# A change to a kernel

A Trainium2 kernel in raw Bass. Each change is traced through the code before it is run; then its result is given, and at the end why.

## The inputs

From the reference program:

~~~python
D_MODEL = 2048
BATCH = 1
SEQ = 256
DEPTH = 1
MLSTM_HEADS = 8
MLSTM_QK_DIM = D_MODEL // 16
MLSTM_V_DIM = D_MODEL // 8
MLSTM_QK_WIDTH = MLSTM_HEADS * MLSTM_QK_DIM
MLSTM_WIDTH = MLSTM_HEADS * MLSTM_V_DIM
CHUNK = 128
CONV_WIDTH = D_MODEL
CONV_K = 3
D_FF = ((8 * D_MODEL // 3 + 255) // 256) * 256
EPS = 1e-6
IN_SIZES = (MLSTM_QK_WIDTH, MLSTM_QK_WIDTH, MLSTM_WIDTH, MLSTM_WIDTH,
            MLSTM_HEADS, MLSTM_HEADS,
            CONV_WIDTH, CONV_WIDTH, CONV_WIDTH,
            D_MODEL, D_MODEL)
IN_WIDTH = sum(IN_SIZES)
kernel_name = "hybrid_mlstm_shortconv_gated_block"
_drawn_inputs = setup_inputs
def setup_inputs(seed: int = 0) -> dict:
    key = jax.random.key(seed)
    ks = jax.random.split(key, 16)
    f32 = jnp.float32
    nrm = lambda k, shape, scale: (jax.random.normal(k, shape, f32) * scale).astype(f32)
    x = jax.random.normal(ks[0], (BATCH, SEQ, D_MODEL), f32)
    norm_mix = 1.0 + nrm(ks[1], (DEPTH, D_MODEL), 0.02)
    w_in = nrm(ks[2], (DEPTH, D_MODEL, IN_WIDTH), D_MODEL ** -0.5)
    b_igate = nrm(ks[3], (DEPTH, MLSTM_HEADS), 0.1)
    b_fgate = (jnp.linspace(3.0, 6.0, MLSTM_HEADS, dtype=f32)[None, :]
               + nrm(ks[4], (DEPTH, MLSTM_HEADS), 0.1))
    conv_w = nrm(ks[5], (DEPTH, CONV_K, CONV_WIDTH), CONV_K ** -0.5)
    mh_norm = 1.0 + nrm(ks[6], (DEPTH, MLSTM_WIDTH), 0.02)
    w_branch_a = nrm(ks[7], (DEPTH, MLSTM_WIDTH, D_MODEL), MLSTM_WIDTH ** -0.5)
    w_branch_b = nrm(ks[8], (DEPTH, CONV_WIDTH, D_MODEL), CONV_WIDTH ** -0.5)
    w_out = nrm(ks[9], (DEPTH, D_MODEL, D_MODEL), D_MODEL ** -0.5)
    norm_ffn = 1.0 + nrm(ks[10], (DEPTH, D_MODEL), 0.02)
    w_gate = nrm(ks[11], (DEPTH, D_MODEL, D_FF), D_MODEL ** -0.5)
    w_up = nrm(ks[12], (DEPTH, D_MODEL, D_FF), D_MODEL ** -0.5)
    w_down = nrm(ks[13], (DEPTH, D_FF, D_MODEL), D_FF ** -0.5)
    norm_final = 1.0 + nrm(ks[14], (D_MODEL,), 0.02)
    return {"x": x, "norm_mix": norm_mix, "w_in": w_in, "b_igate": b_igate, "b_fgate": b_fgate,
            "conv_w": conv_w, "mh_norm": mh_norm, "w_branch_a": w_branch_a,
            "w_branch_b": w_branch_b, "w_out": w_out, "norm_ffn": norm_ffn,
            "w_gate": w_gate, "w_up": w_up, "w_down": w_down, "norm_final": norm_final}
def setup_inputs(seed=0):
    import zlib
    import numpy as np
    out = dict(_drawn_inputs(seed))
    spreads = {}
    factors = {'b_igate': 64.0, 'mh_norm': 8.0, 'norm_ffn': 4.4, 'norm_final': 7.775}
    for name, (base, spread) in spreads.items():
        noise = np.random.default_rng([zlib.crc32(name.encode()), seed]).standard_normal(out[name].shape)
        drawn = base * np.exp(spread * noise) if base else spread * noise
        out[name] = __import__('jax').numpy.asarray(drawn.astype(out[name].dtype))
    for name, factor in factors.items():
        out[name] = (out[name] * factor).astype(out[name].dtype)
    return out
~~~

## The kernel

This version passes the check below. Parts that the changes do not touch are left out, as marked.

~~~python
from contextlib import ExitStack
import numpy as np
import concourse.bass as bass
from concourse import mybir
ALU = mybir.AluOpType
ACT = mybir.ActivationFunctionType
AX = mybir.AxisListType
F32 = mybir.dt.float32
F32R = mybir.dt.float32r
P = 128
COLS = 512
RAW_SLOTS = 4
SPLIT_SLOTS = 2
KB = 4
MASKED = -1e30
STEPS = "ssSsSsSs"
# ... lines 17 to 22 stand in the diff
def pair_banks(odd):
    main, other = (0, 4) if odd else (4, 0)
    names = ("P2", "Q5", "Q3", "Q4")
    others = ("P1", "P6", "P7", "FREE")
    return {n: main + k for k, n in enumerate(names)} | {n: other + k for k, n in enumerate(others)}
def starts(turn):
    return isinstance(turn, int) and turn == 0
class Chunk:
    def __init__(self, at, turn=0, stride=0):
        self.at, self.turn, self.stride = at, turn, stride
    def count(self, more):
        return self.at + more + self.turn * self.stride
    def landed(self, other=0):
        return 16 * ((self.at - other) // RAW_SLOTS + 1) + self.turn * (16 * self.stride // RAW_SLOTS)
    def next(self):
        return Chunk(self.at + 1, self.turn, self.stride)
    @property
    def raw(self):
        return self.at % RAW_SLOTS
    @property
    def split(self):
        return self.at % SPLIT_SLOTS
def hybrid_block(nc, x, norm_mix, w_in, b_igate, b_fgate, conv_w, mh_norm, w_branch_a, w_branch_b,
                 w_out, norm_ffn, w_gate, w_up, w_down, norm_final, out):
    _, SEQ, D = x.shape
    H = b_igate.shape[1]
    DK, DV = D // 16, D // 8
    CHUNK = 128
    RT = SEQ // P
    KC = D // P
    F = w_gate.shape[2]
    FC = F // P
    NB = D // COLS
    FB = F // COLS
    TAPS = conv_w.shape[1]
# ... lines 58 to 60 left out
    C_QK, C_V, C_O = 0, 2 * H * DK, 2 * H * DK + H * DV
# ... lines 62 to 65 left out
    BC = KC // KB
    G_QK = 0
    G_V = G_QK + 4 * BC
    G_CONV = G_V + 4 * BC
# ... lines 70 to 75 left out
    A_V, A_CONV = 4, 8
# ... lines 77 to 86 left out
    w_in_k, w_a_k, w_b_k, w_out_k = by_k(w_in), by_k(w_branch_a), by_k(w_branch_b), by_k(w_out)
    w_gate_k, w_up_k, w_down_k = by_k(w_gate), by_k(w_up), by_k(w_down)
    with ExitStack() as ctx:
        BASE = -(-nc.sbuf_base // 64) * 64
        CH = KB * COLS * 4
        AT = KC * SEQ * 4
        RING = BASE
        R1 = RING + (RAW_SLOTS + 2 * SPLIT_SLOTS) * CH
        R2 = R1 + 2 * AT
        R3 = R2 + 2 * AT
        Z = R3 + 2 * AT
        def at(name, shape, dt, offset):
            return nc.alloc_sbuf_tensor_at(name, shape, dt, offset=offset)
        w_raw = at("w_raw", [P, RAW_SLOTS, CH // 4], F32, RING)
        w_hi = at("w_hi", [P, SPLIT_SLOTS, CH // 4], F32R, RING + RAW_SLOTS * CH)
        w_lo = at("w_lo", [P, SPLIT_SLOTS, CH // 4], F32R, RING + (RAW_SLOTS + SPLIT_SLOTS) * CH)
        xT_hi, xT_lo = at("xT_hi", [P, KC, SEQ], F32R, R1), at("xT_lo", [P, KC, SEQ], F32R, R1 + AT)
# ... lines 104 to 106 left out
        wg = at("wg", [P, KC, P], F32R, R2 + AT)
        qk = at("qk", [P, RT, 2 * H * DK], F32, R3)
# ... lines 109 to 118 left out
        HALF_CH = 3 * COLS * 4
# ... lines 120 to 124 left out
        t_raw = at("t_raw", [P, 3, COLS], F32, s + 2 * HALF_CH)
# ... lines 126 to 131 left out
        VX = RT * H * (DV + 1) * 4
        vx = at("vx", [P, RT, H, DV + 1], F32, Z)
# ... lines 134 to 140 left out
        diag = at("diag", [P, RT, P], F32, s)
        r_row = at("r_row", [P, SEQ], F32, s + 1024)
        ones_p = at("ones_p", [P, P], F32, s + 2048)
# ... lines 144 to 149 left out
        r_a, r_lf, r_t, r_b, r_M, r_bM, r_negM = (row(n, k) for k, n in enumerate(
            ["r_a", "r_lf", "r_t", "r_b", "r_M", "r_bM", "r_negM"]))
        r_emc, r_wk, r_int = row("r_emc", 7), row("r_wk", 8, 1), at("r_int", [H, 1, P], F32, s + 8704)
        neg = at("neg", [64, RT, P], F32R, s + 1024 * 2)
        sel = [at(f"sel{b}", [64, RT, P], F32R, s + 1024 * b) for b in range(2)]
# ... lines 155 to 160 stand in the diff
        merged = at("merged", [P, RT, COLS], F32, Z + 2 * AT + 8192)
        f_raw[1] = at("f_raw1", [P, KB, SEQ], F32, Z + 2 * AT + 8192)
        f_raw[3] = at("f_raw3", [P, KB, SEQ], F32, Z + 2 * AT)
        form_raw1 = at("form_raw1", [P, 12, P], F32, Z)
        a_hi, a_lo = at("a_hi", [P, 2, 2, SEQ], F32R, R3), at("a_lo", [P, 2, 2, SEQ], F32R, R3 + AT)
        ND = len(DOWN_S)
# ... lines 167 to 176 left out
        ident = at("ident", [P, P], F32, s)
# ... lines 178 to 180 left out
        cols = at("cols", [P, 6, H], F32, s + 1920)
        head_cols = at("head_cols", [P, 2, 6], F32, s + 2112)
        gate_bias = at("gate_bias", [H, 2], F32, s + 2176)
        half = at("half", [P, 2 * H], F32, s + 2208)
# ... lines 185 to 188 left out
        r_x = at("r_x", [P, 2, RT], F32, s + 2464)
        den = at("den", [P, 4], F32, s + 2496)
        sums = at("sums", [P, RT], F32, s + 2528)
        pick = at("pick", [64, H], F32, s + 2560)
# ... lines 193 to 195 left out
        V_MIX, V_MH, V_FN, V_TAP = 0, KC, 2 * KC, 3 * KC
        ps = ctx.enter_context(nc.psum_tensor("ps", [P, 8, COLS], F32))
        def sem(name):
            return ctx.enter_context(nc.semaphore(name))
        raw_landed = [sem(f"raw_landed{n}") for n in range(RAW_SLOTS)]
        half_landed, half_hi = sem("half_landed"), sem("half_hi")
        hi_split, lo_split = sem("hi_split"), sem("lo_split")
        hi_used, lo_used = sem("hi_used"), sem("lo_used")
        act_out, dve_out = sem("act_out"), sem("dve_out")
# ... lines 205 to 207 left out
        setup, setup2 = sem("setup"), sem("setup2")
        x_squared, x_mean, x_rstd, diag_done = sem("x_squared"), sem("x_mean"), sem("x_rstd"), sem("diag_done")
        vec_turned, vec_ready = sem("vec_turned"), sem("vec_ready")
        x_turned, x_hi_done, x_lo_done = sem("x_turned"), sem("x_hi_done"), sem("x_lo_done")
        gw_hi, gw_lo, gates_done = sem("gw_hi"), sem("gw_lo"), sem("gates_done")
        neg_hi, neg_lo = sem("neg_hi"), sem("neg_lo")
        rows_dve, rows_act = sem("rows_dve"), sem("rows_act")
        cols_turned, cols_ready = sem("cols_turned"), sem("cols_ready")
# ... lines 216 to 230 left out
        t_step, t_hi_done, t_lo_done = sem("t_step"), sem("t_hi_done"), sem("t_lo_done")
# ... lines 232 to 235 left out
        silu_done = sem("silu_done")
# ... lines 237 to 243 stand in the diff
        block = ctx.enter_context(nc.Block())
        GRP_HM, GRP_M, GRP_F = 0, NB, 2 * NB
        HI_HM, HI_M = 0, NB * KB
        S_TURNS = STEPS.count("S")
        S_BEFORE = [STEPS[:j].count("S") for j in range(2 * BC)]
        T_STEPS = 3
        FORM_STEPS = (0, 5, 10)
# ... lines 251 to 256 stand in the diff
        def down_chunk(c):
            return Chunk(G_DOWN + c)
# ... lines 259 to 265 stand in the diff
            d = DOWN_S.index(c % DN)
            return down_chunk(c // DN * DN + DOWN_S[d - 1] if d else DN * (c // DN - 1) + D_LAST)
        def units(half):
            w = w_hi if half == 0 else w_lo
            return w[:].rearrange("p s (u n) -> p s u n", u=4)
        @block.sync
        def _(sp):
            def load(chunk, source):
                if not (isinstance(chunk.turn, int) and chunk.count(0) < RAW_SLOTS):
                    sp.wait_ge(lo_split, chunk.count(1 - RAW_SLOTS))
                dst = w_raw[:, chunk.raw, :]
# ... lines 277 to 279 left out
            def load_block(at_chunk, turn, stride, w, col):
                for q in range(BC):
                    load(Chunk(at_chunk + q, turn, stride), w[:, q * KB:(q + 1) * KB, bass.ds(col, COLS)])
# ... lines 283 to 303 left out
            sp.dma_start(wg_raw[:], w_in_k[:, :, C_GATES:C_GATES + 2 * H]).then_inc(small_landed[1], 16)
# ... lines 305 to 314 stand in the diff
            with sp.Fori(0, NB) as i:
                load_block(G_O, i, BC, w_in_k, C_O + i * COLS)
# ... lines 317 to 433 left out
        def _(act):
            copy = lambda o, i, **kw: nc.scalar.activation(o, i, ACT.Copy, **kw)
            def split(chunk, landed=None):
                if landed is None:
                    act.wait_ge(raw_landed[chunk.raw], chunk.landed(2 * FB * BC if chunk.at >= G_DOWN else 0))
                else:
                    act.wait_ge(*landed)
                if not (isinstance(chunk.turn, int) and chunk.count(0) < SPLIT_SLOTS):
                    act.wait_ge(hi_used, chunk.count(1 - SPLIT_SLOTS))
                    act.wait_ge(lo_split, chunk.count(1 - SPLIT_SLOTS))
                copy(w_hi[:, chunk.split, :], w_raw[:, chunk.raw, :]).then_inc(hi_split, 1)
            def take(chunk, pair, dst, func=ACT.Copy):
                act.wait_ge(lo_used, chunk.count(1))
                for r in range(RT):
                    last = nc.scalar.activation(dst[:, r, :], ps[:, 2 * pair + r, :], func, scale=r_x[:, 0, r:r + 1])
                last.then_inc(act_out, 1)
# ... lines 450 to 475 left out
            def qk_turn(i):
                for n in range(2):
                    for q in range(BC):
                        c = Chunk(G_QK + n * BC + q, i, 2 * BC)
                        split(c.next())
                    take(c, n, qk[:, :, bass.ds((i * 2 + n) * COLS, COLS)])
            for q in range(BC):
# ... lines 483 to 496 left out
                if q == 3:
                    act.wait_ge(small_landed[1], 16)
                    act.wait_ge(setup2, 5)
                    copy(wg[:, :, 0:64].rearrange("p k (g c) -> p k g c", g=2)[:, :, :, 0:H],
# ... lines 501 to 512 stand in the diff
                act.wait_ge(rows_act, 1)
                nc.scalar.activation(r_t[:], r_t[:], ACT.Ln, bias=1.0).then_inc(rows_act, 1)
            def gate_rows_2():
                act.wait_ge(rows_dve, 17)
                nc.scalar.activation(r_wk[:, 0, :], r_a[:, 0, :], ACT.Exp, bias=r_negM[:, 0, P - 1:P])
# ... lines 518 to 542 stand in the diff
                    act.wait_ge(cu_lo, d)
                copy(pT[:, :, 32:32 + SEQ], bank_kt(6)).then_inc(p_copied, 1)
                for k in range(KB):
                    last = copy(uT[:, k, :], bank_kt(6)[:, k, :],
                                scale=vecT[:, bass.ds(V_TAP + (TAPS - 1) * KC + k + d * KB, 1)])
# ... lines 548 to 551 left out
            def conv_turn(i):
# ... lines 553 to 556 left out
                def carried(b):
                    act.wait_ge(second_done, i * 2 + b + 1)
                    if not (first and b == 0):
                        act.wait_ge(h1_done, i * 2 + b)
                    copy(inter[:], ps[:, 7, 0:DV + 1], scale=head_cols[:, b, INT:INT + 1]).then_inc(inter_out, 1)
# ... lines 562 to 567 stand in the diff
                        if not first:
                            cu_high(i - 1)
# ... lines 570 to 644 left out
            def pair_split(j, i):
                c = Chunk(G_FFN + j, i, 2 * BC)
# ... lines 647 to 653 stand in the diff
                    act.wait_ge(lo_used, Chunk(G_FFN + last, i, 2 * BC).count(1))
                copy(t_hi[:], t_raw[:].rearrange("p u n -> p (u n)")).then_inc(t_hi_done, 1)
                split(c, (t_step, before * T_STEPS + T_STEPS))
            def f_high(b, turned, halves=1, at_half=0):
                for h in (range(at_half, at_half + 1) if halves > 1 else (0,)):
                    act.wait_ge(f_turned, turned + h)
                    ks = range(h * KB // halves, (h + 1) * KB // halves)
                    src = (bank_kt(4) if halves == 1 else
# ... lines 662 to 797 left out
        def _(dve):
            V = nc.vector
            def split(chunk):
                dve.wait_ge(hi_split, chunk.count(1))
                if not (isinstance(chunk.turn, int) and chunk.count(0) < SPLIT_SLOTS):
                    dve.wait_ge(lo_used, chunk.count(1 - SPLIT_SLOTS))
                V.tensor_tensor(w_lo[:, chunk.split, :], w_raw[:, chunk.raw, :],
                                w_hi[:, chunk.split, :].bitcast(F32), ALU.subtract).then_inc(lo_split, 1)
# ... lines 806 to 831 left out
            for q in range(BC):
# ... lines 833 to 835 left out
                if q == 3:
                    dve.wait_ge(x_rstd, RT)
                    dve.wait_ge(setup, 3)
                    for r in range(RT):
                        V.tensor_scalar(out=diag[:, r, :], in0=ident[:], scalar1=r_x[:, 0, r:r + 1], scalar2=None,
                                        op0=ALU.mult).then_inc(diag_done, 1)
                    dve.wait_ge(gw_hi, 1)
# ... lines 843 to 851 stand in the diff
            def gate_rows_1():
                dve.wait_ge(gates_done, 1)
                dve.wait_ge(small_landed[2], 32)
                flat_row = lambda r: r[:].rearrange("h r t -> h (r t)")
                step(V.tensor_copy(r_row[:], ps[:, 7, 0:SEQ]), 1)
                for n, (at_row, r) in enumerate(((0, r_a), (32, r_lf), (64, r_t), (96, r_b))):
                    V.tensor_tensor(flat_row(r), ps[at_row:at_row + H, 6, 0:SEQ], r_row[at_row:at_row + H, :],
                                    ALU.mult).then_inc(rows_dve, 1)
                dve.wait_ge(rows_dve, 5)
                V.scalar_tensor_tensor(out=r_a[:], in0=r_a[:], scalar=gate_bias[:, 0:1], in1=r_t[:], op0=ALU.add,
                                       op1=ALU.add).then_inc(rows_dve, 1)
                step(V.scalar_tensor_tensor(out=r_lf[:], in0=r_lf[:], scalar=gate_bias[:, 1:2], in1=r_b[:],
                                            op0=ALU.add, op1=ALU.add), 7)
                V.scalar_tensor_tensor(out=r_t[:], in0=r_lf[:], scalar=-1.0, in1=r_lf[:], op0=ALU.mult,
                                       op1=ALU.min).then_inc(rows_dve, 1)
            def gate_rows_2():
# ... lines 868 to 880 left out
                V.tensor_tensor(r_bM[:, 1, :], r_M[:, 1, :], r_b[:, 1, :], ALU.add).then_inc(rows_dve, 1)
# ... lines 882 to 903 stand in the diff
                        out=uT[:, k, :], in0=pT[:, k, PAD + j:PAD + j + SEQ],
                        scalar=vecT[:, bass.ds(V_TAP + j * KC + k + d * KB, 1)], in1=uT[:, k, :],
# ... lines 906 to 920 left out
            def conv_turn(i):
# ... lines 922 to 934 left out
                STEPS = 7
# ... lines 936 to 945 left out
                for j in range(3 * BC):
                    c = Chunk(G_CONV + j, i, 3 * BC)
# ... lines 948 to 958 stand in the diff
                                            scalar1=pick[:, bass.ds(i * 2 + b, 1)],
# ... lines 960 to 1043 left out
            def pair_split(j, i):
                c = Chunk(G_FFN + j, i, 2 * BC)
# ... lines 1046 to 1079 stand in the diff
                    ks = slice(h * KB // halves, (h + 1) * KB // halves)
                    kf = slice(b * KB + ks.start, b * KB + ks.stop)
                    V.tensor_tensor(fT_lo[:, kf, :], f_raw[b][:, ks, :], fT_hi[:, kf, :].bitcast(F32),
                                    ALU.subtract).then_inc(f_lo_done, 1)
            def forms(g, raw, plain):
                a, b = f_raw[g], f_raw[g + 2]
                sums = KB - plain
# ... lines 1087 to 1145 left out
                        V.tensor_tensor(c_up[:, 0, :], ps[:, banks["P6"], :], c_gate[:, 0, :],
                                        ALU.add).then_inc(u_step, 1)
                        dve.wait_ge(u_step, i * 2 + 1)
                        V.tensor_tensor(c_gate[:, 1, :], ps[:, banks["P7"], :], c_up[:, 0, :],
                                        ALU.add).then_inc(u_step, 1)
# ... lines 1151 to 1172 left out
                def add(n, out, name, in1, op):
                    if n < 4:
                        dve.wait_ge(bank_done, i * 3 + n)
                    else:
                        dve.wait_ge(lo_used, Chunk(G_FFN + 2 * BC - 1, i, 2 * BC).count(1))
                    V.tensor_tensor(out, ps[:, banks[name], :], in1, op).then_inc(c_step, 1)
# ... lines 1179 to 1215 left out
                        V.tensor_tensor(block_of(x1, r, first), bank("Q5"), block_of(x1, r, first),
                                        ALU.add).then_inc(extra_out, 1)
                elif part == 1:
                    dve.wait_ge(p1_out, FB + g + 1)
                    V.tensor_tensor(c_up[:, 0, :], bank("P6"), c_gate[:, 0, :], ALU.add).then_inc(extra_out, 1)
                    dve.wait_ge(extra_out, done + 3)
                    V.tensor_tensor(c_gate[:, 1, :], bank("P7"), c_up[:, 0, :], ALU.add).then_inc(extra_out, 1)
# ... lines 1223 to 1287 left out
        def _(pe):
# ... lines 1289 to 1334 left out
            for q in range(BC):
                if q > 0:
                    pe.wait_ge(x_lo_done, (q + 1) * KB)
                project(Chunk(G_QK + q), 0, xT_hi, xT_lo, q, midway=(lambda: turn_x(q + 1)) if q + 1 < NB else None)
# ... lines 1339 to 1367 stand in the diff
                    pe.wait_ge(staged, i * 2 + b + 1)
# ... lines 1369 to 1384 left out
                def head_second(b):
                    pe.wait_ge(state_out, i * 2 + b + 1)
                    pe.wait_ge(h0_done, i * 2 + b + 1)
                    T.matmul(ps[:, 6, 0:DV + 1], head_sc[:, b, 1, :], vx[:, 1, i * 2 + b, :], start=True, stop=True)
# ... lines 1389 to 1401 stand in the diff
                        if first:
                            pe.wait_ge(cols_ready, 1)
# ... lines 1404 to 1518 left out
            SUMS = (("P1", "A11", 1), ("P6", "S2", 0), ("P7", "D1", 5), ("P2", "A12", 3), ("Q5", "S1", 4),
                    ("Q3", "S4", 2), ("Q4", "A22", 6))
            PLAIN = (("P2", "A11", 1), ("P2", "A12", 3), ("Q5", "A21", 0), ("Q5", "A22", 2),
                     ("Q3", "D1", 0), ("Q3", "D2", 2), ("Q4", "A21", 1), ("Q4", "A22", 3))
            def pair_step(j, i, odd):
# ... lines 1524 to 1531 left out
                begins = lambda name: j == (FIRST_S if name in extra else 0)
                own = lambda name: [p for p in parts if p[0] == name]
# ... lines 1534 to 1538 left out
                def low(part):
                    name, tile, u = part
                    return T.matmul(ps[:, banks[name], :], tile_of(0, k, tile), moving(1, u), start=False,
# ... lines 1542 to 1548 stand in the diff
                        for part in own(name):
# ... lines 1550 to 1587 left out
            ffn_turn(0, False)
# ... lines 1589 to 1599 stand in the diff
                def tile(part, name):
                    if name[0] == "A":
                        r = int(name[1]) - 1
                        return (a_hi, a_lo)[part][:, c % 2, int(name[2]) - 1, r * P:(r + 1) * P]
                    n = 4 * DOWN_S.index(c % DN) + ("D1", "S1", "S2", "S4").index(name)
                    return (down_form_hi, down_form_lo)[part][:, n, :]
                def moving(half, u):
                    if u < 4:
                        return units(half)[:, chunk.split, u, :]
                    return (t_hi, t_lo)[half][:, (u - 4) * COLS:(u - 3) * COLS]
# ... lines 1610 to 1617 left out
            def down(c):
# ... lines 1619 to 1625 stand in the diff
                    pe.wait_ge(down_form_lo_done, DOWN_S.index(s) + 1)
                    pe.wait_ge(t_hi_done, down_turns(c) + 1)
                begun = set()
# ... lines 1629 to 1634 left out
                for n, part in enumerate(parts):
                    name = part[0]
                    ends = s == (D_LAST if name in EXTRA else DN - 1)
                    last = low(part, ends and name not in [p[0] for p in parts[n + 1:]])
                last.then_inc(lo_used, 1)
            for c in range(2 * DN - 2):
# ... lines 1641 to 1650 left out
                if c == 1:
                    pe.wait_ge(dve_out, V_FFN + FB)
# ... lines 1653 to 1659 stand in the diff
                    if r == 0:
                        pe.wait_ge(hi_split, chunk.count(1))
# ... lines 1662 to 1692 left out
~~~

## The check

Each version is built for the chip and then run in the instruction-level simulator with its race detector on. The run must end, and the outputs must be finite and agree with the reference within bounds. A version can fail by a data race, a semaphore race, a deadlock, NaN or inf, wrong values, a read of memory that it has not written, or a refusal by the build. The simulator fills memory that was never written with NaN and refuses most reads of bytes that still belong to an earlier tile.

## Change 1, to the kernel above

~~~diff
--- before.py
+++ after.py
@@ -17,6 +17,11 @@
 PAIR_OF = (0, 2, 3, 1, 4, 6, 5, 7)
 LAST_S = 6
 PLAIN_OF = (3, 2)
+FRONT_S = ((4, 6), (2, 4, 6), (2, 4, 6))
+FRONT_BANKS = [{n: at + k for at, names in ((4 - p % 2 * 4, ("P2", "Q3", "Q4", "E")),
+                                            (p % 2 * 4, ("P1", "P6", "P7", "Q5")))
+                for k, n in enumerate(names)} for p in range(len(FRONT_S))]
+FORM_STEPS_X = (2, 4, 6)
 DOWN_S = (3, 6, 9, 12, 15, 18)
 DOWN_BANKS = [{n: at + k for at, names in ((4 * g, ("P2", "Q3", "Q4", "E")), (4 - 4 * g, ("P1", "P6", "P7", "Q5")))
                for k, n in enumerate(names)} for g in range(2)]
@@ -155,6 +160,13 @@
         s += 9216
         inter = at("inter", [P, DV + 1], F32, s)
         num = at("num", [P, DV + 1], F32, s + 1056)
+        t_hi_x, t_lo_x = at("t_hi_x", [P, 3 * COLS], F32R, R2), at("t_lo_x", [P, 3 * COLS], F32R, R2 + 6144)
+        t_raw_x = at("t_raw_x", [P, 3, COLS], F32, R2 + AT + 8192)
+        x_pick = at("x_pick", [P, 3, 2, SEQ], F32, R2 + AT + 8192)
+        x_form_raw = at("x_form_raw", [P, 3, 4, P], F32, R2 + 6144)
+        x_form_hi = at("x_form_hi", [P, 3, 4, P], F32R, R3 + AT)
+        x_form_lo = at("x_form_lo", [P, 3, 4, P], F32R, R3 + AT + 6144)
+        c_x = at("c_x", [P, 2, RT, COLS], F32, Z + VX + 4096 + KB * (SEQ + 32) * 4)
         mT_hi, mT_lo = at("mT_hi", [P, KC, SEQ], F32R, Z), at("mT_lo", [P, KC, SEQ], F32R, Z + AT)
         gate = at("gate", [P, RT, COLS], F32, Z + 2 * AT)
         prod = at("prod", [P, RT, COLS], F32, Z + 2 * AT + 4096)
@@ -237,7 +249,10 @@
         a_hi_staged, a_lo_staged = sem("a_hi_staged"), sem("a_lo_staged")
         down_form_step, down_form_hi_done, down_form_lo_done = (sem("down_form_step"), sem("down_form_hi_done"),
                                                                 sem("down_form_lo_done"))
-        extra_out, main_out = sem("extra_out"), sem("main_out")
+        extra_out = sem("extra_out")
+        x_picked, x_form_step, x_form_hi_done, x_form_lo_done = (sem("x_picked"), sem("x_form_step"),
+                                                                 sem("x_form_hi_done"), sem("x_form_lo_done"))
+        xp1_out, x_extra, x_main = sem("xp1_out"), sem("x_extra"), sem("x_main")
         down_done, y_sum, y_squared, y_total = sem("down_done"), sem("y_sum"), sem("y_squared"), sem("y_total")
         eps_set, y_rstd, y_gained = sem("eps_set"), sem("y_rstd"), sem("y_gained")
         y_left, y_right, stored_left = sem("y_left"), sem("y_right"), sem("stored_left")
@@ -251,6 +266,15 @@
         FIRST_S = STEPS.index("S")
         FORM_AT = (0, 10, 22)
         F_BLOCKS = NB - 1
+        FRONT_AT = (G_QK + 2 * BC, G_V, G_V + 2 * BC)
+        FRONT = len(FRONT_AT)
+        T_FRONT = sum(len(s) for s in FRONT_S)
+        X_EXTRA = X_MAIN = 4
+        def front_turns(p, j):
+            return sum(len(s) for s in FRONT_S[:p]) + FRONT_S[p].index(j)
+        def front_s_before(p, j):
+            d = FRONT_S[p].index(j)
+            return Chunk(FRONT_AT[p] + FRONT_S[p][d - 1] if d else FRONT_AT[p - 1] + FRONT_S[p - 1][-1])
         DN = FC // 2
         D_LAST = DOWN_S[-1]
         EXTRA_STEPS, MAIN_STEPS = 8, 4
@@ -259,7 +283,7 @@
         def is_down_s(c):
             return c < 2 * DN and c % DN in DOWN_S
         def down_turns(c):
-            return S_TURNS * FB + c // DN * ND + DOWN_S.index(c % DN)
+            return T_FRONT + S_TURNS * FB + c // DN * ND + DOWN_S.index(c % DN)
         def s_chunk_before(c):
             if c == DOWN_S[0]:
                 return Chunk(G_FFN + LAST_S, FB - 1, 2 * BC)
@@ -305,10 +329,12 @@
             sp.dma_start(gate_bias[:, 0:1], b_igate.rearrange("o h -> h o")).then_inc(small_landed[2], 16)
             sp.dma_start(gate_bias[:, 1:2], b_fgate.rearrange("o h -> h o")).then_inc(small_landed[2], 16)
             load_block(G_QK + BC, 0, 0, w_in_k, C_QK + COLS)
-            for n in range(2, 4):
-                load_block(G_QK + n * BC, 0, 0, w_in_k, C_QK + n * COLS)
-            with sp.Fori(0, 4) as i:
-                load_block(G_V, i, BC, w_in_k, C_V + i * COLS)
+            for p, c in enumerate((C_QK + 2 * COLS, C_V, C_V + 2 * COLS)):
+                for j in range(2 * BC):
+                    chunk = Chunk(FRONT_AT[p] + j)
+                    sp.wait_ge(lo_split, chunk.count(1 - RAW_SLOTS))
+                    sp.dma_start(w_raw[:, chunk.raw, :].rearrange("p (k n) -> p k n", k=2),
+                                 w_in_k[:, 2 * j:2 * j + 2, c:c + 2 * COLS]).then_inc(raw_landed[chunk.raw], 16)
             with sp.Fori(0, NB) as i:
                 for n, c in enumerate((C_CB, C_CC, C_CX)):
                     load_block(G_CONV + n * BC, i, 3 * BC, w_in_k, c + i * COLS)
@@ -501,12 +527,6 @@
                          wg_raw[:].rearrange("p k (g c) -> p k g c", g=2)).then_inc(gw_hi, 1)
             act.wait_ge(x_rstd, RT)
             take(c, 0, qk[:, :, 0:COLS])
-            for q in range(BC):
-                c = Chunk(G_QK + BC + q)
-                split(c.next())
-            take(c, 1, qk[:, :, COLS:2 * COLS])
-            with act.Fori(1, 2) as i:
-                qk_turn(i)
             def gate_rows_1():
                 act.wait_ge(rows_dve, 8)
                 nc.scalar.activation(r_t[:], r_t[:], ACT.Exp).then_inc(rows_act, 1)
@@ -518,25 +538,52 @@
                 nc.scalar.activation(r_int[:, 0, :], r_negM[:, 1, :], ACT.Exp, bias=r_bM[:, 0, P - 1:P])
                 nc.scalar.activation(r_emc[:], r_bM[:], ACT.Exp, scale=-1.0).then_inc(rows_act, 1)
                 copy(neg[0:H, :, :], r_negM[:]).then_inc(neg_hi, 1)
-            def v_turn(i):
-                for n in range(2):
-                    for q in range(BC):
-                        c = Chunk(G_V + n * BC + q, i, 2 * BC)
-                        split(c.next())
-                        if starts(i) and n == 0 and q == 0:
-                            act.wait_ge(setup2, 7)
-                            gate_rows_1()
-                        if starts(i) and n == 0 and q == 2:
-                            gate_rows_2()
-                    act.wait_ge(lo_used, c.count(1))
+            for q in range(BC):
+                c = Chunk(G_QK + BC + q)
+                split(c.next())
+                if q == 2:
+                    act.wait_ge(setup2, 7)
+                    gate_rows_1()
+            take(c, 1, qk[:, :, COLS:2 * COLS])
+            gate_rows_2()
+            def front_split(p, j):
+                if j in FRONT_S[p]:
+                    turns = front_turns(p, j)
+                    act.wait_ge(t_step, turns * T_STEPS + T_STEPS)
+                    if turns > 0:
+                        act.wait_ge(lo_used, front_s_before(p, j).count(1))
+                    copy(t_hi_x[:], t_raw_x[:].rearrange("p u n -> p (u n)")).then_inc(t_hi_done, 1)
+                split(Chunk(FRONT_AT[p] + j))
+            def front_out(p):
+                act.wait_ge(x_main, (p + 1) * X_MAIN)
+                for b in range(2):
                     for r in range(RT):
-                        last = copy(vx[:, r, bass.ds(i * 4 + n * 2, 2), 0:DV],
-                                    ps[:, 2 * n + r, :].rearrange("p (h d) -> p h d", h=2),
-                                    scale=r_x[:, 0, r:r + 1])
+                        if p == 0:
+                            dst, src = qk[:, r, (2 + b) * COLS:(3 + b) * COLS], c_x[:, b, r, :]
+                        else:
+                            h = 4 * (p - 1) + 2 * b
+                            dst = vx[:, r, h:h + 2, 0:DV]
+                            src = c_x[:, b, r, :].rearrange("p (h d) -> p h d", h=2)
+                        last = copy(dst, src, scale=r_x[:, 0, r:r + 1])
                     last.then_inc(act_out, 1)
-            v_turn(0)
-            with act.Fori(1, 2) as i:
-                v_turn(i)
+            for p in range(FRONT):
+                for j in range(2 * BC):
+                    if j < 2 * BC - 1:
+                        front_split(p, j + 1)
+                    elif p < FRONT - 1:
+                        front_split(p + 1, 0)
+                    else:
+                        split(Chunk(G_CONV))
+                    if p == 0 and j == 0:
+                        act.wait_ge(x_form_step, 3)
+                        copy(x_form_hi[:], x_form_raw[:]).then_inc(x_form_hi_done, 1)
+                    if p > 0 and j == 0:
+                        front_out(p - 1)
+                    if j == FRONT_S[p][-1] + 1:
+                        act.wait_ge(lo_used, Chunk(FRONT_AT[p] + j).count(0))
+                        if p > 0:
+                            act.wait_ge(act_out, 2 + 2 * p)
+                        copy(c_x[:, 1, 0, :], ps[:, FRONT_BANKS[p]["P1"], :]).then_inc(xp1_out, 1)
             def p_taken(d):
                 act.wait_ge(p_turned, d + 1)
                 if not starts(d):
@@ -562,6 +609,8 @@
                 for j in range(3 * BC):
                     c = Chunk(G_CONV + j, i, 3 * BC)
                     split(c.next())
+                    if j == 0 and first:
+                        front_out(FRONT - 1)
                     if j == 0 and not first:
                         p_taken(i - 1)
                     if j == 2:
@@ -647,7 +696,7 @@
                 if STEPS[j] == "s":
                     split(c, (pair_landed[c.raw], 32 * (j // RAW_SLOTS + 1) + i * 64))
                     return
-                before = S_BEFORE[j] + i * S_TURNS
+                before = T_FRONT + S_BEFORE[j] + i * S_TURNS
                 act.wait_ge(t_step, before * T_STEPS + T_STEPS)
                 if not (starts(i) and j == FIRST_S):
                     last = max(k for k in range(-2 * BC, j) if STEPS[k] == "S")
@@ -843,9 +892,6 @@
                     part = lambda c: wg[:, :, c:c + 64].rearrange("p k (g c) -> p k g c", g=2)[:, :, :, 0:H]
                     V.tensor_tensor(part(64), wg_raw[:].rearrange("p k (g c) -> p k g c", g=2), part(0).bitcast(F32),
                                     ALU.subtract).then_inc(gw_lo, 1)
-            with dve.Fori(1, 4) as i:
-                for q in range(BC):
-                    split(Chunk(G_QK + q, i, BC).next())
             def step(ins, n):
                 ins.then_inc(rows_dve, 1)
                 dve.wait_ge(rows_dve, n)
@@ -882,22 +928,92 @@
                 V.tensor_scalar(out=r_negM[:], in0=r_M[:], scalar1=-1.0, scalar2=None,
                                 op0=ALU.mult).then_inc(rows_dve, 1)
             for q in range(BC):
-                split(Chunk(G_V + q).next())
-                if q == 0:
+                split(Chunk(G_QK + BC + q).next())
+                if q == 2:
                     dve.wait_ge(setup2, 7)
                     gate_rows_1()
-                if q == 1:
+                if q == 3:
                     gate_rows_2()
-                if q == 3:
-                    dve.wait_ge(neg_hi, 1)
-                    V.tensor_tensor(neg[32:32 + H, :, :], r_negM[:], neg[0:H, :, :].bitcast(F32),
-                                    ALU.subtract).then_inc(neg_lo, 1)
-                    V.tensor_tensor(pick[:], ident[0:64, 0:H], ident[0:64, 32:32 + H], ALU.add).then_inc(neg_lo, 1)
-            with dve.Fori(1, 4) as i:
-                for q in range(BC):
-                    split(Chunk(G_V + q, i, BC).next())
-            dve.wait_ge(cols_turned, 1)
-            V.tensor_copy(cols[:].rearrange("p a h -> p (a h)"), ps[:, 7, 0:6 * H]).then_inc(cols_ready, 1)
+            raw_units = w_raw[:].rearrange("p s (u n) -> p s u n", u=4)
+            def sums_of(c, before, sums):
+                raw = raw_units[:, c.raw]
+                V.tensor_tensor(sums[:, 0:2, :], raw[:, 0:1, :].to_broadcast([P, 2, COLS]), raw[:, 1:3, :],
+                                ALU.add).then_inc(t_step, 1)
+                dve.wait_ge(t_step, before * T_STEPS + 1)
+                V.tensor_tensor(raw[:, 0, :], sums[:, 0, :], raw[:, 2, :], ALU.add).then_inc(t_step, 1)
+                dve.wait_ge(t_step, before * T_STEPS + 2)
+                V.tensor_tensor(sums[:, 2, :], raw[:, 0, :], raw[:, 3, :], ALU.add).then_inc(t_step, 1)
+            def front_sums(p, j):
+                chunk = Chunk(FRONT_AT[p] + j)
+                turns = front_turns(p, j)
+                dve.wait_ge(raw_landed[chunk.raw], chunk.landed())
+                if turns > 0:
+                    dve.wait_ge(t_lo_done, turns)
+                sums_of(chunk, turns, t_raw_x)
+            def front_split(p, j):
+                if j in FRONT_S[p]:
+                    turns = front_turns(p, j)
+                    dve.wait_ge(t_hi_done, turns + 1)
+                    V.tensor_tensor(t_lo_x[:], t_raw_x[:].rearrange("p u n -> p (u n)"), t_hi_x[:].bitcast(F32),
+                                    ALU.subtract).then_inc(t_lo_done, 1)
+                split(Chunk(FRONT_AT[p] + j))
+            def x_forms():
+                steps = lambda t: t[:].rearrange("p (g k) t -> p g k t", g=4)[:, 1:4, 0:2, :]
+                dve.wait_ge(x_lo_done, KC)
+                V.tensor_tensor(x_pick[:], steps(xT_hi).bitcast(F32), steps(xT_lo).bitcast(F32),
+                                ALU.add).then_inc(x_picked, 1)
+                dve.wait_ge(x_picked, 1)
+                V.tensor_tensor(x_form_raw[:, :, 0:2, :], x_pick[:, :, 0, :].rearrange("p g (a t) -> p g a t", a=2),
+                                x_pick[:, :, :, P:2 * P], ALU.subtract).then_inc(x_form_step, 1)
+                dve.wait_ge(x_form_step, 1)
+                V.tensor_tensor(x_form_raw[:, :, 2, :], x_form_raw[:, :, 1, :], x_pick[:, :, 0, 0:P],
+                                ALU.subtract).then_inc(x_form_step, 1)
+                dve.wait_ge(x_form_step, 2)
+                V.tensor_tensor(x_form_raw[:, :, 3, :], x_form_raw[:, :, 2, :], x_pick[:, :, 1, 0:P],
+                                ALU.add).then_inc(x_form_step, 1)
+            def front_extra(p):
+                bank = lambda name: ps[:, FRONT_BANKS[p][name], :]
+                done = p * X_EXTRA
+                dve.wait_ge(xp1_out, p + 1)
+                V.tensor_tensor(c_x[:, 0, 0, :], bank("P6"), c_x[:, 1, 0, :], ALU.add).then_inc(x_extra, 1)
+                dve.wait_ge(x_extra, done + 1)
+                V.tensor_tensor(c_x[:, 1, 1, :], bank("P7"), c_x[:, 0, 0, :], ALU.add).then_inc(x_extra, 1)
+                V.tensor_tensor(c_x[:, 0, 0, :], bank("Q5"), c_x[:, 0, 0, :], ALU.subtract).then_inc(x_extra, 1)
+                dve.wait_ge(x_extra, done + 3)
+                V.tensor_tensor(c_x[:, 0, 1, :], bank("Q5"), c_x[:, 1, 1, :], ALU.subtract).then_inc(x_extra, 1)
+            def front_main(p):
+                dve.wait_ge(lo_used, Chunk(FRONT_AT[p] + 2 * BC - 1).count(1))
+                dve.wait_ge(x_extra, (p + 1) * X_EXTRA)
+                for name, b, r in (("P2", 1, 0), ("Q3", 0, 0), ("Q4", 1, 1), ("E", 0, 1)):
+                    V.tensor_tensor(c_x[:, b, r, :], ps[:, FRONT_BANKS[p][name], :], c_x[:, b, r, :],
+                                    ALU.add).then_inc(x_main, 1)
+            for p in range(FRONT):
+                for j in range(2 * BC):
+                    if j == FRONT_S[p][-1] + 1:
+                        front_extra(p)
+                    if p == 0 and j == 0:
+                        x_forms()
+                    if j + 2 in FRONT_S[p]:
+                        front_sums(p, j + 2)
+                    if j < 2 * BC - 1:
+                        front_split(p, j + 1)
+                    elif p < FRONT - 1:
+                        front_split(p + 1, 0)
+                        for s in FRONT_S[p + 1]:
+                            if s < 3:
+                                front_sums(p + 1, s)
+                    else:
+                        split(Chunk(G_CONV))
+                    if p == 0 and j == 1:
+                        dve.wait_ge(x_form_hi_done, 1)
+                        V.tensor_tensor(x_form_lo[:], x_form_raw[:], x_form_hi[:].bitcast(F32),
+                                        ALU.subtract).then_inc(x_form_lo_done, 1)
+                    if p == 0 and j == 2:
+                        dve.wait_ge(neg_hi, 1)
+                        V.tensor_tensor(neg[32:32 + H, :, :], r_negM[:], neg[0:H, :, :].bitcast(F32),
+                                        ALU.subtract).then_inc(neg_lo, 1)
+                        V.tensor_tensor(pick[:], ident[0:64, 0:H], ident[0:64, 32:32 + H], ALU.add).then_inc(neg_lo, 1)
+                front_main(p)
             def tap(d, j):
                 for k in range(KB):
                     last = V.scalar_tensor_tensor(
@@ -948,11 +1064,13 @@
                     split(c.next())
                     if j == 0 and not first:
                         conv_0(i - 1)
+                    if j == 0 and first:
+                        dve.wait_ge(cols_turned, 1)
+                        V.tensor_copy(cols[:].rearrange("p a h -> p (a h)"), ps[:, 7, 0:6 * H]).then_inc(cols_ready, 1)
                     if j == 1:
                         if not first:
                             dve.wait_ge(scored, i * 2)
                         else:
-                            dve.wait_ge(cols_turned, 1)
                             dve.wait_ge(neg_lo, 2)
                         for b in range(2):
                             V.tensor_scalar(out=sel[b][:], in0=neg[:].bitcast(F32),
@@ -1046,34 +1164,25 @@
                 if STEPS[j] == "s":
                     split(c)
                     return
-                before = S_BEFORE[j] + i * S_TURNS
+                before = T_FRONT + S_BEFORE[j] + i * S_TURNS
                 if starts(i) and j == FIRST_S:
                     dve.wait_ge(form_lo_done, 1)
                 dve.wait_ge(t_hi_done, before + 1)
                 V.tensor_tensor(t_lo[:], t_raw[:].rearrange("p u n -> p (u n)"), t_hi[:].bitcast(F32),
                                 ALU.subtract).then_inc(t_lo_done, 1)
                 split(c)
-            raw_units = w_raw[:].rearrange("p s (u n) -> p s u n", u=4)
             def weight_sums(j, i):
                 c = Chunk(G_FFN + j, i, 2 * BC)
-                before = S_BEFORE[j] + i * S_TURNS
+                before = T_FRONT + S_BEFORE[j] + i * S_TURNS
                 dve.wait_ge(pair_landed[c.raw], 32 * (j // RAW_SLOTS + 1) + i * 64)
                 if not (starts(i) and j == FIRST_S):
                     dve.wait_ge(t_lo_done, before)
-                sums_of(c, before)
+                sums_of(c, before, t_raw)
             def down_sums(c):
                 chunk = down_chunk(c)
                 dve.wait_ge(raw_landed[chunk.raw], chunk.landed(2 * FB * BC))
                 dve.wait_ge(t_lo_done, down_turns(c))
-                sums_of(chunk, down_turns(c))
-            def sums_of(c, before):
-                raw = raw_units[:, c.raw]
-                V.tensor_tensor(t_raw[:, 0:2, :], raw[:, 0:1, :].to_broadcast([P, 2, COLS]), raw[:, 1:3, :],
-                                ALU.add).then_inc(t_step, 1)
-                dve.wait_ge(t_step, before * T_STEPS + 1)
-                V.tensor_tensor(raw[:, 0, :], t_raw[:, 0, :], raw[:, 2, :], ALU.add).then_inc(t_step, 1)
-                dve.wait_ge(t_step, before * T_STEPS + 2)
-                V.tensor_tensor(t_raw[:, 2, :], raw[:, 0, :], raw[:, 3, :], ALU.add).then_inc(t_step, 1)
+                sums_of(chunk, down_turns(c), t_raw)
             def f_low(b, done, halves=1, at_half=0):
                 for h in (range(at_half, at_half + 1) if halves > 1 else (0,)):
                     dve.wait_ge(f_hi_done, done + h)
@@ -1339,29 +1448,63 @@
             pe.wait_ge(vec_ready, 1)
             for q in range(BC):
                 project(Chunk(G_QK + BC + q), 2, xT_hi, xT_lo, q)
-            def two_blocks(at_chunk, i, blocks_before):
-                for n in range(2):
-                    pe.wait_ge(act_out, blocks_before + n - 1 + i * 2)
-                    for q in range(BC):
-                        project(Chunk(at_chunk + n * BC + q, i, 2 * BC), 2 * n, xT_hi, xT_lo, q)
-            with pe.Fori(1, 2) as i:
-                two_blocks(G_QK, i, 0)
-            pe.wait_ge(gw_lo, 1)
-            for k in range(KC):
-                T.matmul(ps[:, 6, 0:SEQ], wg[:, k, :], xT_hi[:, k, :], start=(k == 0), stop=False)
-                last = T.matmul(ps[:, 6, 0:SEQ], wg[:, k, :], xT_lo[:, k, :], start=False, stop=(k == KC - 1))
-            pe.wait_ge(diag_done, RT)
-            pe.wait_ge(setup2, 3)
-            for r in range(RT):
-                last = T.matmul(ps[:, 7, r * P:(r + 1) * P], ones_p[:], diag[:, r, :], start=True, stop=True)
-            last.then_inc(gates_done, 1)
-            with pe.Fori(0, 2) as i:
-                two_blocks(G_V, i, A_V)
-            pe.wait_ge(rows_act, 3)
-            for n, r in enumerate((r_a[:, 0, :], r_a[:, 1, :], r_wk[:, 0, :], r_int[:, 0, :], r_emc[:, 0, :],
-                                   r_emc[:, 1, :])):
-                last = T.matmul(ps[:, 7, n * H:(n + 1) * H], r, ident[0:H, 0:H], start=True, stop=True)
-            last.then_inc(cols_turned, 1)
+                if q == 1:
+                    pe.wait_ge(gw_lo, 1)
+                    for k in range(KC):
+                        T.matmul(ps[:, 6, 0:SEQ], wg[:, k, :], xT_hi[:, k, :], start=(k == 0), stop=False)
+                        last = T.matmul(ps[:, 6, 0:SEQ], wg[:, k, :], xT_lo[:, k, :], start=False, stop=(k == KC - 1))
+                    pe.wait_ge(diag_done, RT)
+                    pe.wait_ge(setup2, 3)
+                    for r in range(RT):
+                        last = T.matmul(ps[:, 7, r * P:(r + 1) * P], ones_p[:], diag[:, r, :], start=True, stop=True)
+                    last.then_inc(gates_done, 1)
+            E_SUMS = (("P1", "A11", 1), ("P6", "S2", 0), ("P7", "D1", 5), ("P2", "A12", 3), ("Q5", "S1", 4),
+                      ("Q3", "S4", 2), ("Q4", "A22", 6))
+            E_PLAIN = (("P2", "A11", 1), ("P2", "A12", 3), ("Q3", "A11", 0), ("Q3", "A12", 2),
+                       ("Q4", "A21", 1), ("Q4", "A22", 3), ("E", "A21", 0), ("E", "A22", 2))
+            EXTRA = ("P1", "P6", "P7", "Q5")
+            def front_step(p, j):
+                chunk = Chunk(FRONT_AT[p] + j)
+                banks, s_steps = FRONT_BANKS[p], FRONT_S[p]
+                parts = E_SUMS if j in s_steps else E_PLAIN
+                def tile(part, name):
+                    if name[0] == "A":
+                        r = int(name[1]) - 1
+                        return (xT_hi, xT_lo)[part][:, 2 * j + int(name[2]) - 1, r * P:(r + 1) * P]
+                    n = ("D1", "S1", "S2", "S4").index(name)
+                    return (x_form_hi, x_form_lo)[part][:, FORM_STEPS_X.index(j), n, :]
+                def moving(half, u):
+                    if u < 4:
+                        return units(half)[:, chunk.split, u, :]
+                    return (t_hi_x, t_lo_x)[half][:, (u - 4) * COLS:(u - 3) * COLS]
+                pe.wait_ge(hi_split, chunk.count(1))
+                if j in s_steps:
+                    pe.wait_ge(x_form_lo_done, 1)
+                    pe.wait_ge(t_hi_done, front_turns(p, j) + 1)
+                begun = set()
+                for name, t, u in parts:
+                    begins = name not in begun and j == (s_steps[0] if name in EXTRA else 0)
+                    begun.add(name)
+                    T.matmul(ps[:, banks[name], :], tile(0, t), moving(0, u), start=begins, stop=False)
+                    last = T.matmul(ps[:, banks[name], :], tile(1, t), moving(0, u), start=False, stop=False)
+                last.then_inc(hi_used, 1)
+                pe.wait_ge(lo_split, chunk.count(1))
+                for n, (name, t, u) in enumerate(parts):
+                    ends = (j == (s_steps[-1] if name in EXTRA else 2 * BC - 1) and
+                            name not in [q[0] for q in parts[n + 1:]])
+                    last = T.matmul(ps[:, banks[name], :], tile(0, t), moving(1, u), start=False, stop=ends)
+                last.then_inc(lo_used, 1)
+            for p in range(FRONT):
+                for j in range(2 * BC):
+                    if p == 0 and j == 0:
+                        pe.wait_ge(rows_dve, 5)
+                    if p == 0 and j == FRONT_S[0][0]:
+                        pe.wait_ge(act_out, 2)
+                    if p > 0 and j == 0:
+                        pe.wait_ge(x_extra, p * X_EXTRA)
+                    if p > 0 and j == FRONT_S[p][0]:
+                        pe.wait_ge(x_main, p * X_MAIN)
+                    front_step(p, j)
             def conv_turn(i):
                 first = starts(i)
                 def head_turn(b):
@@ -1389,13 +1532,22 @@
                     T.matmul(ps[:, 7, 0:DV + 1], head_qkT[:, b, 1, :], head_C[:, b, :], start=True,
                              stop=True).then_inc(second_done, 1)
                 for j in range(3 * BC):
-                    if j == 0:
+                    if j == 0 and first:
+                        pe.wait_ge(x_extra, FRONT * X_EXTRA)
+                    if j == 0 and not first:
                         pe.wait_ge(act_out, A_CONV - 1 + i * 2)
                     if j == BC:
                         pe.wait_ge(act_out, A_CONV + i * 2)
                     if j == 2 * BC and not first:
                         pe.wait_ge(dve_out, i)
                     project(Chunk(G_CONV + j, i, 3 * BC), 2 * (j // BC), xT_hi, xT_lo, j % BC)
+                    if j == 0 and first:
+                        pe.wait_ge(rows_act, 3)
+                        pe.wait_ge(x_main, FRONT * X_MAIN)
+                        for n, r in enumerate((r_a[:, 0, :], r_a[:, 1, :], r_wk[:, 0, :], r_int[:, 0, :],
+                                               r_emc[:, 0, :], r_emc[:, 1, :])):
+                            last = T.matmul(ps[:, 7, n * H:(n + 1) * H], r, ident[0:H, 0:H], start=True, stop=True)
+                        last.then_inc(cols_turned, 1)
                     if j == 0 and not first:
                         turn_p(i - 1)
                     if j == 2:
@@ -1542,7 +1694,7 @@
                                     stop=final(name) and part is own(name)[-1])
                 pe.wait_ge(hi_split, c.count(1))
                 if STEPS[j] == "S":
-                    pe.wait_ge(t_hi_done, S_BEFORE[j] + i * S_TURNS + 1)
+                    pe.wait_ge(t_hi_done, T_FRONT + S_BEFORE[j] + i * S_TURNS + 1)
                 if j == 2 * BC - 1:
                     pe.wait_ge(lo_split, c.count(1))
                     for name in dict.fromkeys(p[0] for p in parts):
@@ -1589,11 +1741,6 @@
             with pe.Fori(0, FB // 2) as i:
                 ffn_turn(i * 2 + 1, True)
                 ffn_turn(i * 2 + 2, False)
-            DOWN_SUMS = (("P1", "A11", 1), ("P6", "S2", 0), ("P7", "D1", 5), ("P2", "A12", 3), ("Q5", "S1", 4),
-                         ("Q3", "S4", 2), ("Q4", "A22", 6))
-            DOWN_PLAIN = (("P2", "A11", 1), ("P2", "A12", 3), ("Q3", "A11", 0), ("Q3", "A12", 2),
-                          ("Q4", "A21", 1), ("Q4", "A22", 3), ("E", "A21", 0), ("E", "A22", 2))
-            EXTRA = ("P1", "P6", "P7", "Q5")
             def down_operands(c):
                 chunk = down_chunk(c)
                 banks = DOWN_BANKS[c // DN]
@@ -1619,7 +1766,7 @@
                 g, s = c // DN, c % DN
                 chunk = down_chunk(c)
                 high, low = down_operands(c)
-                parts = DOWN_SUMS if is_down_s(c) else DOWN_PLAIN
+                parts = E_SUMS if is_down_s(c) else E_PLAIN
                 pe.wait_ge(hi_split, chunk.count(1))
                 pe.wait_ge(a_lo_staged, c + 1)
                 if is_down_s(c):
@@ -1653,7 +1800,7 @@
                     for h in range(2):
                         turn_half(c_up, h, DOWN_BANKS[0][("P7", "Q5")[h]], act_turned)
             for r in range(RT):
-                own = DOWN_PLAIN[4 * r:4 * r + 4]
+                own = E_PLAIN[4 * r:4 * r + 4]
                 for c in (2 * DN - 2, 2 * DN - 1):
                     chunk = down_chunk(c)
                     high, low = down_operands(c)
~~~

### Trace

1. Hunks, in order.
 - Constants: FRONT_S, FRONT_BANKS, FORM_STEPS_X.
 - SBUF: t_hi_x, t_lo_x, t_raw_x, x_pick, x_form_raw/hi/lo, c_x, placed in R2, R3+AT and Z.
 - Semaphores x_picked, x_form_*, xp1_out, x_extra, x_main; main_out removed.
 - FRONT_AT, T_FRONT, front_turns, front_s_before; down_turns is offset by T_FRONT.
 - SP: 24 front chunks loaded as two k rows by 1024 columns.
 - Act: qk and v turns replaced by front_split, front_out and the P1 copy; gate rows moved earlier; front_out(2) in conv turn 0.
 - DVE: sums_of gains a destination; front_sums, front_split, x_forms, front_extra, front_main; cols copy moved to conv j 0.
 - PE: gate matmuls moved to q 1; front_step; conv waits changed; transposes of rows moved into conv.
 - FFN and down: offsets by T_FRONT, tables renamed.

2. Numbers. KC=16, BC=4, G_V=16, G_CONV=32, so FRONT_AT=(8,16,24), with 8 steps each. T_FRONT=2+3+3=8. Turns are 0,1 for p=0, 2,3,4 for p=1, and 5,6,7 for p=2.

3. Loads. Chunk 8+j takes k=2j and 2j+1, columns c to c+1023, as units B11, B12, B21, B22. It waits for `lo_split` at chunk-3, meaning the previous occupant of the raw slot has been split. Slots and 16-increments follow `landed()`. This agrees.

4. Is the algebra right? sums_of gives t0=B11+B12, t1=B11+B21, raw0=B11+B12+B21, t2=all four. x_forms gives D1=A11-A21, S1=A21-A22, S2=S1-A11, S4=S2+A12, in the order tile() uses. V=P6+P1 and W=P7+V. Then W+Q4=A21B12+A22B22, Q5-V+Q3=A11B11+A12B21, Q5-W=A21B11+A22B21, and P1+P2=A11B12+A12B22. The destinations in front_main match. x_pick selects k = 4,5,8,9,12,13, which are steps 2, 4, 6. The algebra holds when each sum is formed once.

5. PSUM. p=0: P2,Q3,Q4,E are banks 4-7 and P1,P6,P7,Q5 banks 0-3; p=1 swaps them. The first write of banks 6 and 7 waits `rows_dve` 5, after r_row and the four multiplies have read them. Banks 0-3 wait `act_out` 2, both takes. At p=1 j=0, banks 0-3 wait `x_extra` 4, whose chain contains xp1_out, so P1 has also been read. At j=2, banks 4-7 wait `x_main` 4. Closed by those lines. The first_mm rule of the Trainium skill's PSUM page (one start clears the bank's bits in the written quadrants) is met, since each name has its own bank and one begin.

6. c_x reuse. front_extra(p) writes it after xp1_out p+1, and Act signals that after `act_out` 2+2p: 4 for p=1, 6 for p=2. That covers front_out(p-1). Closed.

7. Can DVE and Act block at j=7? DVE waits xp1_out before splitting chunk at+8. Act first high-splits at+8, needing lo_split at+7 and hi_used at+7; DVE lo-split chunk at+7 at j=6, and PE needs nothing later for at+6. Neither waits for ever.

8. Run front_sums by hand for p=0. `if j + 2 in FRONT_S[p]` fires at j=2 (chunk 12, turn 0) and j=4 (chunk 14, turn 1). t_step goes 0 to 3, then to 6. Internal waits are 1, 2, then 4, 5, each met only by that call's own increments. Correct.

9. Now the boundary. At p=0, j=7, the branch `elif p < FRONT - 1` runs `for s in FRONT_S[p + 1]: if s < 3: front_sums(p + 1, s)`. FRONT_S[1] is (2,4,6), so front_sums(1, 2) runs: chunk 18, turn 2. t_step reaches 7, 8, 9, with waits 7 and 8. Then front_main(0).

10. At p=1, j=0, is anything preventing a second call? The line is `if j + 2 in FRONT_S[p]: front_sums(p, j + 2)`. 0+2=2 is in (2,4,6), and there is no guard on j or p. front_sums(1, 2) runs again, on the same chunk 18 and turn 2. Its entry waits, raw landed and `t_lo_done` 2, are already met.

11. Consequence inside the second call. The first operation writes t_raw_x[:,0:2], t_step to 10. `dve.wait_ge(t_step, 7)` is met by the first call's 9, so the next operation reads sums[:,0] and writes raw unit 0 with no effective wait on its producer. The third operation reads raw unit 0 behind a wait for 8, also already met. The Trainium skill's VectorE page states that the DRAIN does not make a same-engine read-after-write safe and that AWS's compiler treats one as needing a semaphore. Those two pairs are unordered.

12. Consequence across engines. Act's front_split(1, 2), at p=1 j=1, waits `t_step` 2*3+3=9 and lo_used 15. The earlier waits on its queue, x_main 4 and lo_split 16, are all reached before the second call. So `copy(t_hi_x[:], t_raw_x...)` may read t_raw_x while DVE rewrites it, and the hi split of chunk 18 may read raw unit 0 while it is rewritten. No wait orders them.

13. Values also suffer: the second pass starts from raw0=B11+B12+B21, so raw0 and the three sums are no longer the required ones. Later turns are displaced: turn 3 waits 10 and 11 while t_step already stands at 12, and Act's wait for 12 is met before those sums exist. The same double call recurs at p=1 to p=2. FFN and down waits are then short too.

14. Some of the older tenants of R2 and Z are on lines left out.

15. Weighing. The double call is certain in both p=1 and p=2. Its first effect is an unordered read after write on t_raw_x within DVE, then the overlap with Act; these come before wrong values could be compared. All t_step increments come from one engine in order, so a semaphore race ranks lower. The forecast is a data race.

Verdict before the run: it fails with a data race (chance of passing: 3 in 100).

### Result

The version failed with a data race.

~~~text
RaceCondition: Single-core race (core 0)
READ(t_raw_x_110) without proper synchronization with prior op WRITE(t_raw_x_110) which is DVE instruction #80, but this READ is only synchronized with DVE instructions through #74.
Prior Instruction I-2790 : DVE TensorTensor wait:S[t_lo_done]>=2 out=[dt.float32@t_raw_x_110_set:[[1536, 128], [1, 1024]]] in=[dt.float32@w_raw_49_set+4096:[[8192, 128], [0, 2], [1, 512]], dt.float32@w_raw_49_set+4608:[[8192, 128], [1, 1024]]] op=AluOpType.add  update:S[t_step]++1
Current Instruction I-2792 : DVE TensorTensor wait:S[t_step]>=7 out=[dt.float32@w_raw_49_set+4096:[[8192, 128], [1, 512]]] in=[dt.float32@t_raw_x_110_set:[[1536, 128], [1, 512]], dt.float32@w_raw_49_set+5120:[[8192, 128], [1, 512]]] op=AluOpType.add  update:S[t_step]++1
~~~

## Trying a fix

Steps 9 to 11 found this fault: `front_sums(1, 2)` runs at p=0, j=7 and again at p=1, j=0. The message shows the second call: `t_lo_done` 2 and `t_step` 7 are its waits, and 7 is stale. A repair must leave one call per turn. Guarding the per-step call keeps the early boundary call and mends p=2 too.

~~~diff
--- before.py
+++ after.py
@@ -994,5 +994,5 @@
                     if p == 0 and j == 0:
                         x_forms()
-                    if j + 2 in FRONT_S[p]:
+                    if j > 0 and j + 2 in FRONT_S[p]:
                         front_sums(p, j + 2)
                     if j < 2 * BC - 1:
~~~

The boundary loop now alone forms the sums of step 2 for p=1 and p=2; steps 4 and 6 come from j=2 and j=4. Eight turns give `t_step` 24, which is T_FRONT times T_STEPS, so the FFN offsets agree. For p=0 nothing changes. No wait outside the repeated calls is removed. The remaining risk is a second fault behind the first, mainly older tenants of R2 and Z, such as those under `c_x`, on left-out lines. Chance of passing: 77 in 100.

The patched version passed the check.

The run confirms that one call per turn clears the race and that nothing behind it fails this check, so the doubt about the older tenants of R2 and Z did not come true; the patched version was not run on a chip. The patch cures the fault. It removes only the repeats at p=1 and p=2, keeps the early call at the boundary, and gives up no overlap and no part of the change.

## Why change 1 failed

An absolute wait orders a read after its producer only if the count cannot be reached without that producer. The Trainium skill's VectorE page gives the rule beneath it: DRAIN does not make a same-engine read after write safe. Before the change the front projections used plain splits and formed no sums. A chip would be harmed too (not run): even with perfect ordering the second pass starts from an overwritten raw unit 0, so the sums are wrong.

The trace in hindsight. The forecast was right, and steps 9 to 11 decided it.

Step 12's overlap with Act and step 13's wrong values follow from the code but were not reached by the run. The patched version has neither, since the guard removes the repeated call. Step 14 leaves older tenants of R2 and Z to left-out lines; the pass of the patched version answers that doubt for the simulator only.

To carry over. When a software-pipelined loop issues the next phase's early work at the end of a phase, list every call per phase and step at the boundary and check that each pair occurs once. A duplicated in-place step also leaves absolute semaphore waits already satisfied.
